# A change to a kernel

A Trainium2 kernel in raw Bass. Each change is traced through the code before it is run; then its result is given, and at the end why.

## The inputs

From the reference program:

~~~python
D_MODEL = 1024
BATCH = 1
SEQ = 256
DEPTH = 2
N_MIXERS = 4
D_FF = 2816
MEM_LEN = 256
X_HEADS = 4
X_HEAD_DIM = 128
X_WIDTH = X_HEADS * X_HEAD_DIM
POOL_WINDOWS = (2, 4, 8, 16)
POOL_GROUPS = len(POOL_WINDOWS)
POOL_GROUP_DIM = D_MODEL // POOL_GROUPS
DIFF_HEAD_DIM = 64
DIFF_HEADS = D_MODEL // (2 * DIFF_HEAD_DIM)
DIFF_QK = DIFF_HEADS * 2 * DIFF_HEAD_DIM
DIFF_V = DIFF_HEADS * 2 * DIFF_HEAD_DIM
Q_BLOCK = 128
MLSTM_HEADS = 4
MLSTM_HEAD_DIM = D_MODEL // MLSTM_HEADS
MLSTM_CONV = 4
MLSTM_CHUNK = 64
GLA_HEADS = 4
GLA_KEY_DIM = D_MODEL // 2 // GLA_HEADS
GLA_VALUE_DIM = D_MODEL // GLA_HEADS
GLA_GATE_RANK = 16
GLA_TAU = 16.0
GLA_CHUNK = 64
NORM_EPS = 1e-6
SUBLN_EPS = 1e-5
POOL_IN = D_MODEL + X_WIDTH
DIFF_IN = 2 * DIFF_QK + DIFF_V + X_WIDTH
MLSTM_IN = 4 * D_MODEL + 2 * MLSTM_HEADS + X_WIDTH
GLA_IN = 2 * GLA_HEADS * GLA_KEY_DIM + 2 * D_MODEL + GLA_GATE_RANK + X_WIDTH
MIX_OUT = D_MODEL + X_WIDTH
DEPTH_2 = 1
HEAD_DIM = 64
MOBA_HEADS = 8
def setup_inputs(seed=0):
    out = dict(first_inputs(seed))
    for name, value in second_inputs(seed + 1).items():
        if name != "x":
            out[name + "_2"] = value
    return out
def setup_inputs(seed=0):
    import zlib
    import numpy as np
    out = dict(_drawn_inputs(seed))
    spreads = {}
    factors = {'mem_norm_g': 6.435,
     'b_ada_2': 3.271,
     'norm_attn_2': 6.142,
     'norm_ffn_2': 6.134,
     'norm_final_2': 2.776}
    for name, (base, spread) in spreads.items():
        noise = np.random.default_rng([zlib.crc32(name.encode()), seed]).standard_normal(out[name].shape)
        drawn = base * np.exp(spread * noise) if base else spread * noise
        out[name] = __import__('jax').numpy.asarray(drawn.astype(out[name].dtype))
    for name, factor in factors.items():
        out[name] = (out[name] * factor).astype(out[name].dtype)
    return out
~~~

## The kernel

This version passes the check below. Parts that the changes do not touch are left out, as marked.

~~~python
import math
import concourse.bass as bass
from concourse import mybir
from contextlib import ExitStack
F32 = mybir.dt.float32
F32R = mybir.dt.float32r
I32 = mybir.dt.int32
U32 = mybir.dt.uint32
ALU = mybir.AluOpType
ACT = mybir.ActivationFunctionType
AX = mybir.AxisListType
D = 1024
# ... lines 13 to 21 left out
NG = 4
EARLY = 10
GROUPS = 128 // NG
# ... lines 25 to 28 left out
def program(nc, a, out):
# ... lines 30 to 38 left out
    cols = sb("cols", [128, 104])
# ... lines 40 to 51 left out
    WH = sb("WH", [128, 2, 2048], F32R, stage_a)
    WL = sb("WL", [128, 2, 2048], F32R, stage_a)
# ... lines 54 to 72 left out
    def turn(n):
        return sum(ring(m) == ring(n) for m in range(n + 1))
# ... lines 75 to 148 left out
    CHOSEN = {**{4 * h - 4: (0, h) for h in range(2, 8)}, **{26 + 2 * h: (1, h) for h in range(8)}}
    ALL_CALLS = [(0, 0), (0, 1)] + list(CHOSEN.values())
    CALL_AT = {n: c + 2 for c, n in enumerate(CHOSEN)}
    SORTED = {**{4 * h - 6: (0, h) for h in range(2, 8)}, **{5 + 4 * h: (1, h) for h in range(8)}}
    V_AFTER = {2: (0,), 3: (1,), 4: (2, 3), 5: (4, 5), 6: (6, 7), 7: (8,)}
    U_AFTER = {1: (0,), 2: (1,), 3: (2, 3), 4: (4, 5), 5: (6, 7), 6: (8,), 7: (9,)}
    skin = view(MX + 6144, 16, 128)
    skw = view(MX + 6144, 2, 128)
    candw = view(MX + 6144, 256)
    hot = view(MX + 6144, 16, 16)
    gfin = view(MX + 6144, D)
    eidx = view(MX + 8192, 256).bitcast(I32)
    gate = view(MX + 8448, 2, 8, 16)
    gatec = view(MX + 8448, 256)
# ... lines 163 to 169 stand in the diff
        on_ready on_hi on_lo ik_sq ik_ss ik_std ik_ready idx_products idx_relu idx_summed masked_ready iota_ready pen_ready bias_landed
        sk_landed sk_tr sk_ready htok_tr htok_ready htok_moved sk_scores s_ready gdiff_ready gexp_ready gate_ready
        index_ready dots_ready gelu_ready coef_ready diag_ready v_used g2_diag g2_tr g2_ready gfin_landed
        update_done shifted_ready sqs_ready rstd_made xf_ready fss_ready fstd_ready y_ready stored peer_free""".split()
    S = {n: sem(n) for n in names}
    raw_landed = [sem("raw_landed0"), sem("raw_landed1")]
    uv_landed = [[sem(f"uv_landed{g}{i}") for i in range(NG)] for g in range(4)]
    b_landed = [sem("b_landed0"), sem("b_landed1")]
    def kview(w):
        return w.rearrange("(k p) n -> p k n", p=128)
    chunks = []
    def raw(slot, kind, h, part):
        r = WR[:, slot, :]
        if kind == "cols":
            return r.rearrange("p (k n) -> p k n", k=KT)[:, 4 * part:4 * part + 4, h * 256:h * 256 + 256]
        n = 512 if kind == "group" else 1024
        return r[:, (2 * h + part) * n:(2 * h + part + 1) * n]
    def raw_dst(slot, kind, part):
        r = WR[:, slot, :]
        if kind in ("cols", "pair"):
            return r.rearrange("p (k n) -> p k n", k=KT)[:, :, part * 256:part * 256 + 256]
        return r[:, part * 2048:part * 2048 + 2048].rearrange("p (k n) -> p k n", k=2)
    def split_view(buf, u, kind, part):
        n = 512 if kind == "group" else 1024
        b = buf[:, u, part * n:part * n + n]
        return b.rearrange("p (k n) -> p k n", k=4) if kind == "cols" else b
# ... lines 196 to 201 left out
    def phase(name, add):
        c0 = len(chunks)
        add()
        n = sum(c[1] for c in chunks[c0:])
        phases[name] = dict(U=state["U"], C=c0, n=n, nc=len(chunks) - c0)
        state["U"] += n
    def cols_phase(name, w, starts, index=False):
        def add():
            if index:
                chunks.append(("cols", 2, [kview(w)[:, :, 3072:3328]], "index"))
            for i in range(0, len(starts), 2):
                chunks.append(("cols", 2, [kview(w)[:, :, n0:n0 + 256] for n0 in starts[i:i + 2]], None))
# ... lines 214 to 244 left out
    cols_phase("in2", w2, [side + i + part for side in (0, 1536) for i in (0, 256) for part in (0, 512, 1024)],
               index=True)
    phase("out2", lambda: add_rows(a["w_out_2"][0], [0, 2, 4, 6]))
    cols_phase("wq", a["peer_wq_2"][0], range(0, 2048, 256))
    half_of = []
    for c, ch in enumerate(chunks):
        half_of += [(c, h) for h in range(ch[1])]
    last_half = [max(u for u, (cc, _) in enumerate(half_of) if cc == c) for c in range(len(chunks))]
    slot_loads = []
    total = [0, 0]
    for c, ch in enumerate(chunks):
        total[c % 2] += 16 * (4 if ch[3] == "index" else len(ch[2]))
# ... lines 257 to 262 left out
    for name in phases:
        copy_from[name] = at
        at += 128 * sum(COPIES.get(name, ()))
        copies += sum(n > 0 for n in COPIES.get(name, ()))
        if name.startswith("up"):
            at += 4 * 128 * sum(IN_LOOP)
# ... lines 269 to 279 left out
        if name == "pool_in":
            return actH[:, 12:12 + KT], actL[:, 12:12 + KT]
        return hTh, hTl
    def bank0(name):
        return 0 if name in ("in2", "diff_in", "pool_in") else 4
    CHUNKS = FT // 2
    TURNS = dict(up00=0, pool_in=1, up01=2, up10=3, diff_in=4, up11=5, in2=6, wq=7)
    X_FOR = dict(pool_in="down00", up01="pool_out", up10="down01", diff_in="down10", up11="diff_out")
    def turn_bank(name, pair):
        if name.startswith("up"):
            E = phases[name]["E"]
            return P[4 + (E + 2 + pair) % 4] if pair < 2 else P[pair - 2]
        return P[dict(pool_in=(6, 7, 0, 1), diff_in=(4, 5, 6, 7), in2=(4, 5, 6, 7), wq=(0, 1, 2, 3))[name][pair]]
    def turned_tile(t, k):
# ... lines 294 to 299 stand in the diff
    qtok = view(MX + 512, 256)
    def turned(name, k):
        return turn_bank(name, k // 2)[:, (k % 2) * T:(k % 2) * T + T]
    LAM_INIT = 0.8 - 0.6 * math.exp(-0.3 * 1)
    diff_posted = {o: phases["diff_in"]["E"] + j + 1 for j, o in enumerate(DIFF_ORDER)}
    def heads_of(kind):
        if kind in ("mem0", "mem1"):
            l = int(kind[3])
            xq = xq1 if l else xq0
            return [dict(a=ATT[kind] + h, qk=[(xq[:, h], memK[:, l, h])], v=lambda s, h=h: memV[:, l, s, h * 128:h * 128 + 128],
                         scale=128.0 ** -0.5, base=4, rows=(0, 128), tile=8 + h, diff=False) for h in range(4)]
        if kind == "diff":
            return [dict(a=ATT[kind] + h, base=4, diff=True, head=h, need=diff_posted["q%d" % (h // 2)] if h % 2 == 0 else 0,
                         need_k=diff_posted["k%d" % (h // 2)], need_v=diff_posted["v%d" % (h // 2)]) for h in range(8)]
# ... lines 314 to 328 left out
    def dest_in2(j):
        i, part = divmod(j - 2, 3)
        if part == 2:
            return hV[:, :, i * 256:i * 256 + 256]
        return (hQ, hK)[part][:, 2 * i:2 * i + 2]
# ... lines 334 to 357 left out
            self.eng.wait_ge(self.s, self.n)
    @block.sync
    def _(sp):
        sp.dma_start(xt[:], a["x"][0].rearrange("(a p) n -> p a n", p=128)).then_inc(S["x_landed"], 16)
        def vec(w):
            return w.rearrange("(a n) -> a n", n=128)
        loads = [(rows1, 0, a["norm_g"].rearrange("l s (a n) -> (l s a) n", n=128), 48), (rows1, G_MEM, vec(a["mem_norm_g"]), 8),
                 (rows1, G_POOL, vec(a["pool_scale"][0]), 8), (rows1, G_ATT, vec(a["norm_attn_2"][0]), 8),
                 (rows1, G_FFN, vec(a["norm_ffn_2"][0]), 8), (rows1, G_C, vec(a["c_2"][0]), 8),
                 (rows1, G_FIN, vec(a["final_norm_g"]), 8), (rows1, G_DIFF, a["diff_norm_g"], 1),
                 (rows2, 0, vec(a["b_ada_2"][0]), 48)]
        for r, at, src, n in loads:
            sp.dma_start(r[at:at + n, :], src).then_inc(S["rows_landed"], 16)
# ... lines 371 to 377 stand in the diff
                r = WR[:, c % 2, :].rearrange("p (k n) -> p k n", k=KT)
                for at, n0, n in ((256, 3328, 64), (320, 3328, 64), (384, 3392, 4)):
                    sp.dma_start(r[:, :, at:at + n], kview(w2)[:, :, n0:n0 + n]).then_inc(raw_landed[c % 2], 16)
        def raw_dst_of(slot, kind, part):
            if kind == "group":
                return WR[:, slot, part * 1024:part * 1024 + 1024].rearrange("p (k n) -> p k n", k=4)
            return raw_dst(slot, kind, part)
        def copy_rows(at, n):
            for q, table in enumerate((a["peer_u_2"][0], a["peer_v_2"][0])):
                sp.dma_start(uv_rows[bass.ds(at, n), q * D:q * D + D], table[bass.ds(at, n), :]).then_inc(S["uv_copied"], 16)
        def copy_chunk(name, c):
            n = COPIES.get(name, ())
            if c < len(n) and n[c]:
                copy_rows(copy_from[name] + 128 * sum(n[:c]), 128 * n[c])
        def load_up(i, f):
            p = phases[f"up{i}{f}"]
            loop_from = copy_from[f"up{i}{f}"] + 128 * sum(COPIES[f"up{i}{f}"])
            for c in range(3):
                load(p["C"] + c)
                copy_chunk(f"up{i}{f}", c)
                if i == f == 0 and c == 1:
                    sp.dma_start(memin, a["mem"][0].rearrange("(a p) n -> p a n", p=128)).then_inc(S["mem_landed"], 16)
            w = kview(a["ffn_w_up"][i, f])
            with sp.Fori(0, 4) as r:
                for j in range(2):
                    c = 3 + j
                    sp.wait_ge(S["lo_ready"], r * 4 + last_half[p["C"] + c - 2] + 1)
                    for g in range(2):
                        sp.dma_start(raw_dst_of((p["C"] + c) % 2, "pair", g),
                                     w[:, :, bass.ds(r * 512 + (g * FF + c * 256), 256)]).then_inc(raw_landed[(p["C"] + c) % 2], 16)
                    copy_rows(r * (128 * sum(IN_LOOP)) + (loop_from + 128 * sum(IN_LOOP[:j])), 128 * IN_LOOP[j])
# ... lines 409 to 415 left out
        sp.wait_ge(S["index_ready"], len(ALL_CALLS))
        sp.dma_start(gfin, a["norm_final_2"].partition_broadcast(128)).then_inc(S["gfin_landed"], 16)
        for t in range(2):
            for q in range(2):
                sp.wait_ge(S["y_ready"], 2 * t + q + 1)
                sp.dma_start(out[0, t * 128:t * 128 + 128, q * 512:q * 512 + 512], xt[:, t, q * 512:q * 512 + 512])\
                    .then_inc(S["stored"], 16)
        sp.wait_ge(S["stored"], 64)
    @block.gpsimd
    def _(pool):
        chain = Chain(pool, S["pool_chain"])
# ... lines 427 to 446 left out
        def ada_piece(i):
            if 2 <= i < 11:
                pool.wait_ge(S["ada_done"], i - 1)
            for q in range(4):
                at = i * 512 + q * 128
                pool.dma_start(adaW[:], wada[:, :, at:at + 128]).then_inc(S["ada_landed"], 16)
                pool.wait_ge(S["ada_landed"], i * 64 + 16 * q + 16)
# ... lines 454 to 456 left out
                nc.gpsimd.tensor_tensor(ADA_SUMS[i][:, q * 128:q * 128 + 128], adaW[:, 0], adaW[:, 1], ALU.add)\
                    .then_inc(S["ada_sum"], 1)
                pool.wait_ge(S["ada_sum"], 4 * i + q + 1)
# ... lines 460 to 485 left out
        for c in (slice(0, 128), parts[1]):
            nc.gpsimd.tensor_tensor(band[:, :, c], band[:, :, c], ident[:].unsqueeze(1).broadcast_to([128, 4, 128]), ALU.subtract)\
                .then_inc(S["band_ready"], 1)
        ada_piece(3)
        pool.wait_ge(S["x_ready"], X_AFTER["pool_out"])
# ... lines 491 to 519 left out
        pool.dma_start(grow, a["final_norm_g"].partition_broadcast(128)).then_inc(S["grow_landed"], 16)
# ... lines 521 to 530 left out
                pool.wait_ge(S["pen_ready"], 2)
                nc.gpsimd.tensor_tensor(bias2[:, i % 2], bias2[:, i % 2], pen.unsqueeze(1).broadcast_to([128, 2, W2]), ALU.add)\
                    .then_inc(S["bias_ready"], 1)
        def gather(n):
            call = ALL_CALLS.index((n // GROUPS, n % GROUPS * NG // 16))
            pool.wait_ge(S["index_ready"], call + 1)
            if n == EARLY:
                pool.wait_ge(S["half_used"], len(half_of))
            for i in range(NG):
                at = n * NG + i
                if user_before(n) is not None:
                    pool.wait_ge(S["v_used"], NG * user_before(n) + i + 1)
                pool.indirect_dma_start(rows_uv(n)[:, i, :], None, uv_rows,
                                        bass.IndirectOffsetOnAxis(ap=eidx[:, at:at + 1], axis=0)).then_inc(uv_landed[ring(n)][i], 16)
# ... lines 545 to 551 stand in the diff
        mm = nc.tensor.matmul
        def product(o, wh, wl, xh, xl, first, last, skip=False):
            mm(o, wh, xh, start=first, stop=False, skip_group_check=skip)
            mm(o, wh, xl, start=False, stop=False, skip_group_check=skip)
# ... lines 556 to 562 stand in the diff
            if pieces is not None:
                order = [(b, k) for k in range(KT) for b in range(2)]
            for i, (b, k) in enumerate(order):
# ... lines 566 to 572 stand in the diff
                last = product(P[bank0(name) + e][:, b * 256:b * 256 + 256], WH[:, u, c:c + 128], WL[:, u, c:c + 128],
                               xh[:, k], xl[:, k], k == 0 and (b == 0 or pieces is None), k == KT - 1, pieces is not None)
            last.then_inc(S["half_used"], 1)
        def values_half(U, E, name=None):
            u, e = U % 2, bank0(name) - 4 + E % 2
            ah, al = operands(name)
            pe.wait_ge(S["lo_part"], U + 1)
            pe.wait_ge(S["bank_free"], E - 1)
            for t in range(2):
                o = P[4 + e][:, t * 256:t * 256 + 256]
                for k in range(KT):
                    if t == 0 and k == 4:
                        pe.wait_ge(S["lo_ready"], U + 1)
                    w = slice(k * 256, k * 256 + 256)
                    xh, xl = ah[:, k, t * 128:t * 128 + 128], al[:, k, t * 128:t * 128 + 128]
                    mm(o, xh, WH[:, u, w], start=(k == 0), stop=False)
                    mm(o, xh, WL[:, u, w], start=False, stop=False)
                    last = mm(o, xl, WH[:, u, w], start=False, stop=(k == KT - 1))
            last.then_inc(S["half_used"], 1)
        def rows_half(U, kt0, first, last_half, then=None, middle=None, bank3=None):
            pe.wait_ge(S["lo_part"], U + 1)
            def one(kk, q, t):
                k, w = kt0 + kk, slice(kk * 1024 + q * 512, kk * 1024 + q * 512 + 512)
                o, xh, xl = P[2 * t + q][:], actH[:, k, t * 128:t * 128 + 128], actL[:, k, t * 128:t * 128 + 128]
                mm(o, xh, WH[:, U % 2, w], start=first and kk == 0, stop=False)
                mm(o, xh, WL[:, U % 2, w], start=False, stop=False)
                return mm(o, xl, WH[:, U % 2, w], start=False, stop=last_half and kk == 1)
            if last_half:
                pe.wait_ge(S["lo_ready"], U + 1)
# ... lines 602 to 609 left out
            elif bank3:
                for kk in range(2):
                    if kk:
                        pe.wait_ge(S["lo_ready"], U + 1)
# ... lines 614 to 618 left out
            else:
                for kk in range(2):
                    if kk:
                        if middle:
                            middle()
                        pe.wait_ge(S["lo_ready"], U + 1)
# ... lines 625 to 628 left out
        def turn_columns(name, pairs, src=xt):
            for pair in pairs:
                if name in X_FOR:
                    pe.wait_ge(S["x_ready"], X_AFTER[X_FOR[name]] - (2 if pair < 2 else 0))
# ... lines 633 to 646 left out
        def scale_row(n):
            pe.wait_ge(S["rdiag"], n + 1)
            for t in range(2):
                last = mm(P[2][:, t * 128:t * 128 + 128], ones[:], tdiag[:, t], start=True, stop=True)
            last.then_inc(S["row_made"], 1)
        def ada(name, h):
# ... lines 653 to 655 left out
            pe.wait_ge(S["ada_sum"], 4 * i + 4)
            if i == 8:
                pe.wait_ge(S["row_ready"], 2)
# ... lines 659 to 666 left out
        def split_ready(name):
            pe.wait_ge(S["hl_ready"], 4 * (NORMS[name][2] + 1))
        def first_halves(name, n, before=None):
# ... lines 670 to 673 left out
        def up_product(u, e, h, kk, t):
# ... lines 675 to 677 left out
            mm(o, xh, WH[:, u, w], start=(k == 0), stop=False)
            mm(o, xh, WL[:, u, w], start=False, stop=False)
            return mm(o, xl, WH[:, u, w], start=False, stop=(k == KT - 1))
        def first_chunk(name):
            p, m = phases[name], NORMS[name][2]
            U, E = p["U"], p["E"]
            for h in range(2):
                if h == 0:
                    pe.wait_ge(S["bank_free"], E - 2)
                for kk in range(4):
                    if kk % 2 == 0:
                        pe.wait_ge(S["lo_ready" if kk else "lo_part"], U + h + 1)
                        if h == 0 and kk and name in X_FOR:
                            turn_columns(name, (2, 3))
                        pe.wait_ge(S["hl_ready"], 4 * m + 2 * h + kk // 2 + 1)
                    for t in range(2):
                        last = up_product((U + h) % 2, E, h, kk, t)
                        if h and kk == 3 and t == 0:
                            last.then_inc(S["tile_done"], 1)
                last.then_inc(S["half_used"], 1)
        def act_transposes(E, bank):
# ... lines 699 to 702 left out
            last.then_inc(S["act_tr"], 1)
        def up_chunk(U, u, E, e, before):
            pe.wait_ge(S["lo_part"], U + 1)
            for t in range(2):
                pe.wait_ge(S["bank_free"], E + t - 3)
                for kk in range(4):
                    if t == 0 and kk == 2:
                        pe.wait_ge(S["lo_ready"], U + 1)
                    last = up_product(u, e, 0, kk, t)
            last.then_inc(S["half_used"], 1)
            pe.wait_ge(S["lo_part"], U + 2)
            for kk in range(4):
                if kk == 2:
                    pe.wait_ge(S["lo_ready"], U + 2)
                last = up_product(1 - u, e, 1, kk, 0)
            last.then_inc(S["tile_done"], 1)
# ... lines 719 to 722 left out
        def ffn(i, f, then=None, after_first=None, before_down=None):
# ... lines 724 to 728 left out
            def transposes(c, r=0):
                if c >= 2:
                    pe.wait_ge(S["act_lo"], r * 2 + (c0 + c - 1))
# ... lines 732 to 740 left out
            for v in range(p["n"]):
                pe.wait_ge(S["act_lo"], c0 + (CHUNKS if v >= 2 else CHUNKS - 1 if v else CHUNKS - 2))
                if before_down:
                    before_down(v)
                rows_half(p["U"] + v, 2 * v, v == 0, v == FT // 2 - 1, then,
                          bank3=None if v else lambda: pe.wait_ge(S["act_lo"], c0 + CHUNKS - 1))
# ... lines 747 to 852 left out
        pe.wait_ge(S["hl_ready"], 4 * NORMS["pool_in"][2] + 4)
# ... lines 854 to 857 left out
        def windows(g):
            pe.wait_ge(S["bank_free"], p["E"] + 3 + g)
            if g == 0:
                pe.wait_ge(S["band_ready"], 2)
                pe.wait_ge(S["row_ready"], 1)
# ... lines 863 to 869 left out
        def mix(g):
            U, E = pg["U"] + g // 2, pg["E"] + g
            pe.wait_ge(S["pool_lo"], g + 1)
            pe.wait_ge(S["lo_ready"], U + 1)
            pe.wait_ge(S["bank_free"], E - 1)
            for b in range(2):
                for c in range(2):
                    w = ((g % 2) * 2 + c) * 256 + b * 128
                    last = product(P[E % 2][:, b * 256:b * 256 + 256], WH[:, U % 2, w:w + 128], WL[:, U % 2, w:w + 128],
# ... lines 879 to 933 left out
        for half_of_rows in range(2):
            pe.wait_ge(S["rows_scaled"], 2 * half_of_rows + 2)
# ... lines 936 to 938 left out
        U, E = p["U"] + 1, p["E"] + 1
        u, o = U % 2, P[bank0("in2") + E % 2]
        pe.wait_ge(S["lo_ready"], U + 1)
        pe.wait_ge(S["bank_free"], E - 1)
        for k in range(KT):
            c = k * 256
            product(o[:, 0:T], WH[:, u, c:c + 128], WL[:, u, c:c + 128], hTh[:, k], hTl[:, k], k == 0, k == KT - 1)
        for t in range(2):
            for k in range(KT):
# ... lines 948 to 950 left out
                mm(ot, xh, WH[:, u, w], start=(k == 0), stop=False)
                mm(ot, xh, WL[:, u, w], start=False, stop=False)
                last = mm(ot, xl, WH[:, u, w], start=False, stop=(k == KT - 1))
# ... lines 954 to 958 left out
        pe.wait_ge(S["g1_diag"], 1)
        for k in range(KT):
            last = mm(P[2 + k // 4][:, (k % 4) * 128:(k % 4) * 128 + 128], ones[:], adaW[:, k], start=True, stop=True)
        last.then_inc(S["g1_tr"], 1)
# ... lines 963 to 1008 left out
        def out2_last():
            U = phases["out2"]["U"] + 3
            pe.wait_ge(S["lo_ready"], U + 1)
            for kk in range(2):
                k = 6 + kk
                pe.wait_ge(S["o_ready"], ATT["moba"] + k + 1)
                for q, t in LAST_ORDER:
                    w = slice(kk * 1024 + q * 512, kk * 1024 + q * 512 + 512)
                    o, xh, xl = P[2 * t + q][:], actH[:, k, t * 128:t * 128 + 128], actL[:, k, t * 128:t * 128 + 128]
                    mm(o, xh, WH[:, U % 2, w], start=False, stop=False)
                    mm(o, xh, WL[:, U % 2, w], start=False, stop=False)
                    last = mm(o, xl, WH[:, U % 2, w], start=False, stop=kk == 1)
# ... lines 1021 to 1024 left out
        for i in range(PAIRS + 1):
# ... lines 1026 to 1034 left out
            if i in OUT2_SLOTS:
                if OUT2_SLOTS[i] == 0:
                    pe.wait_ge(S["bank_free"], p["E"] + 14)
                    pe.wait_ge(S["g1_ready"], 2)
# ... lines 1039 to 1044 left out
        def turn_tile(t):
            for n in range(2):
                pe.wait_ge(S["rows_scaled"], 4 + 2 * t + n + 1)
# ... lines 1048 to 1055 left out
        def rows_of_h(t):
            pe.wait_ge(S["hl_ready"], 32 + 4 * t + 4)
# ... lines 1058 to 1061 left out
        def first_tile():
            U = WQ_U
            pe.wait_ge(S["lo_ready"], U + 1)
            for k in range(KT):
                if k % 2 == 0:
                    pe.wait_ge(S["hl_ready"], 32 + k // 2 + 1)
                w = slice(k * 256, k * 256 + 256)
                xh, xl = hTh[:, k, 0:128], hTl[:, k, 0:128]
                mm(QT[:, 0:256], xh, WH[:, U % 2, w], start=(k == 0), stop=False)
                mm(QT[:, 0:256], xh, WL[:, U % 2, w], start=False, stop=False)
                last = mm(QT[:, 0:256], xl, WH[:, U % 2, w], start=False, stop=(k == KT - 1))
            last.then_inc(S["tile_used"], 1)
            pe.wait_ge(S["qtok_ready"], 1)
            for b in range(2):
                last = nc.tensor.transpose(QT[:, 256 + b * 128:256 + b * 128 + 128], qtok[:, b * 128:b * 128 + 128], ident[:])
            last.then_inc(S["qtok_turned"], 1)
            pe.wait_ge(S["tile_posted"], 1)
            pe.wait_ge(S["sk_ready"], 1)
            pe.wait_ge(S["x_ready"], X_AFTER["out2"])
            scores_of(0, 0).then_inc(S["first_scores"], 1)
# ... lines 1082 to 1087 left out
        pe.wait_ge(S["x_ready"], X_AFTER["out2"] - 3)
# ... lines 1089 to 1108 left out
        def experts(n, r=0):
            t = n // GROUPS
            pe.wait_ge(S["diag_ready"], r * 4 + (n + 1))
            for i in range(NG):
                for q in range(2):
                    last = mm(P[2 * t + q][:], diag[:, n % 2, i], rows_uv(n)[:, i, D + q * 512:D + q * 512 + 512],
                              start=n % GROUPS == 0 and i == 0, stop=n % GROUPS == GROUPS - 1 and i == NG - 1, skip_group_check=True)
# ... lines 1116 to 1133 left out
        for n in range(EARLY, GROUPS + 8):
            experts(n)
        with pe.Fori(0, GROUPS // 4 - 3) as r:
            for n in range(GROUPS + 8, GROUPS + 12):
                experts(n, r)
        for n in range(2 * GROUPS - 4, 2 * GROUPS):
            experts(n)
    @block.scalar
    def _(act):
        copy = ACT.Copy
        def split(U):
            if U >= len(half_of):
                return
            c, h = half_of[U]
            kind = chunks[c][0]
            if U >= 2:
                act.wait_ge(S["half_used"], U - 1)
            act.wait_ge(raw_landed[c % 2], slot_loads[c])
            for part in range(2):
                nc.scalar.activation(split_view(WH, U % 2, kind, part), raw(c % 2, kind, h, part), copy)\
                    .then_inc(S["hi_ready" if part else "hi_part"], 1)
        def split_loop(U, r):
            c, h = half_of[U]
            act.wait_ge(S["half_used"], r * 4 + (U - 1))
            act.wait_ge(raw_landed[c % 2], r * 32 + slot_loads[c])
            for part in range(2):
                nc.scalar.activation(split_view(WH, U % 2, "pair", part), raw(c % 2, "pair", h, part), copy)\
                    .then_inc(S["hi_ready" if part else "hi_part"], 1)
        def late_norm(name):
            n, gain, m = NORMS[name]
            i, xh = TURNS[name], operands(name)[0]
            def high(q):
                act.wait_ge(S["x_tr"], 4 * i + q + 1)
                for k in (2 * q, 2 * q + 1):
                    last = nc.scalar.activation(xh[:, k], turned(name, k), copy, scale=cols[:, gain + k:gain + k + 1])
                last.then_inc(S["hh_ready"], 1)
            def square(t):
                last = nc.scalar.activation(sqj[:, t], xt[:, t], ACT.Square, accum_out=ssum[:, t:t + 1])
                if t:
                    last.then_inc(S["sum_ready"], 1)
# ... lines 1174 to 1178 left out
            if name in X_FOR:
                act.wait_ge(S["x_ready"], X_AFTER[X_FOR[name]])
# ... lines 1181 to 1190 left out
            act.wait_ge(S["sum_ready"], i + 1)
            nc.scalar.activation(rtok, ssum, ACT.Sqrt, bias=eps[:, 0:1], scale=1.0 / D).then_inc(S["std_ready"], 1)
        def scale_row(n):
            act.wait_ge(S["row_made"], n + 1)
            nc.scalar.activation(rstd[:], P[2][:, 0:T], copy).then_inc(S["row_ready"], 1)
# ... lines 1196 to 1199 left out
        def gate_silu(E, e, t):
            if t == 0 or e >= 2:
                act.wait_ge(S["bank_free"], E + t - 1)
            nc.scalar.activation(SIL[:, t], P[4 + (e + t) % 4][:, 0:T], ACT.Silu, scale=rtok[:, t:t + 1]).then_inc(S["sil_ready"], 1)
        def hi_act(c, bank, tiles):
            act.wait_ge(S["act_tr"], c + 1)
            nc.scalar.activation(tiles, bank[:], copy).then_inc(S["act_hi"], 1)
        def ffn(i, f, between=None):
# ... lines 1208 to 1213 left out
            def step(c):
                split(U + 2 * c + 2)
                act.wait_ge(S["tile_done"], c0 + c + 1)
# ... lines 1217 to 1227 left out
            with act.Fori(0, 4) as r:
                for c in (1, 2):
                    split_loop(U + 2 * c + 2, r)
                    act.wait_ge(S["tile_done"], r * 2 + (c0 + c + 1))
# ... lines 1232 to 1309 left out
        def silu_c():
            nc.scalar.activation(silc[:], cols[:, G_C:G_C + KT], ACT.Silu).then_inc(S["silc_ready"], 1)
        def mem_norm(v):
# ... lines 1313 to 1322 left out
            if v in (6, 7):
                if v == 6:
                    act.wait_ge(S["half_used"], phases["down00"]["U"])
                for q in (2 * v - 12, 2 * v - 11):
                    act.wait_ge(S["hn_ready"], q + 1)
                    nc.scalar.activation(hTh[:, 2 * q:2 * q + 2], NT[:, 2 * q:2 * q + 2], copy).then_inc(S["hh_ready"], 1)
        ffn(0, 0, mem_norm)
        act.wait_ge(S["hl_ready"], 8)
# ... lines 1331 to 1374 left out
        def subnorm_hi(b):
            for r, bank in enumerate(SUB_BANKS[b]):
                h = 4 * b + 2 * r
                act.wait_ge(S["oss_ready"], h // 2 + 1)
                nc.scalar.activation(actH[:, h:h + 2].rearrange("p a b -> p (a b)"), P[bank][:], copy, scale=cols[:, 97:98])\
# ... lines 1380 to 1402 left out
        for n, (q, t) in enumerate(QUARTERS):
            c = slice(q * 512, q * 512 + 512)
            act.wait_ge(S["x_ready"], X_AFTER["down11"] - 3 + n)
            nc.scalar.activation(sqj[:, t, c], xt[:, t, c], ACT.Square, accum_out=fsums[:, 0, q, t:t + 1])
            act.wait_ge(S["xg_ready"], n + 1)
            last = nc.scalar.activation(xgj[:, t, c], xg[:, t, c], ACT.Square, accum_out=fsums[:, 1, q, t:t + 1])
        last.then_inc(S["fin_sums"], 1)
        act.wait_ge(S["fin_m"], 1)
# ... lines 1411 to 1413 left out
        def shifted_high(name, gains, shift):
            for q in range(4):
# ... lines 1416 to 1419 left out
                last.then_inc(S["hh_ready"], 1)
# ... lines 1421 to 1431 left out
        last.then_inc(S["g1_diag"], 1)
# ... lines 1433 to 1440 left out
        act.wait_ge(S["g1_tr"], 1)
        for q in range(2):
            nc.scalar.activation(g1row[:, q * 512:q * 512 + 512], P[2 + q][:], copy).then_inc(S["g1_ready"], 1)
# ... lines 1444 to 1490 left out
        def squares(t):
            for q in range(2):
                act.wait_ge(S["x_ready"], X_AFTER["out2"] - 3 + 2 * t + q)
                last = nc.scalar.activation(gsqj[:, q], xt[:, t, q * 512:q * 512 + 512], ACT.Square,
                                            accum_out=tk[:, 8 + 2 * t + q:9 + 2 * t + q])
            last.then_inc(S["fin_sums"], 1)
        def tile_std(t):
            act.wait_ge(S["fin_m"], 2 + t)
# ... lines 1499 to 1502 left out
        def tile_high(t):
            for q in range(4):
# ... lines 1505 to 1508 left out
                last.then_inc(S["hh_ready"], 1)
# ... lines 1510 to 1515 left out
        act.wait_ge(S["tile_used"], 1)
        nc.scalar.activation(qtok, QT[:, 0:256], copy).then_inc(S["qtok_ready"], 1)
        act.wait_ge(S["qtok_turned"], 1)
        nc.scalar.activation(pQ[:, 0, :, 0:128], QT[:, 256:512].rearrange("p (a b) -> p a b", a=2), copy).then_inc(S["tile_posted"], 1)
        act.wait_ge(S["first_scores"], 1)
        nc.scalar.activation(sks[0][:, 0:2].rearrange("p a b -> p (a b)"), P[2][:, 0:256], copy).then_inc(S["first_out"], 1)
        split(WQ_U + 1)
# ... lines 1523 to 1587 left out
        for n in range(EARLY, GROUPS + 12):
# ... lines 1589 to 1591 left out
            if n == GROUPS + 3:
                variance(0)
        with act.Fori(0, GROUPS // 4 - 3) as r:
            for n in range(GROUPS + 12, GROUPS + 16):
# ... lines 1596 to 1598 left out
    def _(dve):
        chain = Chain(dve, S["dve_chain"])
        tt, ts, stt = nc.vector.tensor_tensor, nc.vector.tensor_scalar, nc.vector.scalar_tensor_tensor
        def split(U):
            if U >= len(half_of):
                return
            c, h = half_of[U]
            kind = chunks[c][0]
            for part in range(2):
                dve.wait_ge(S["hi_ready" if part else "hi_part"], U + 1)
                tt(split_view(WL, U % 2, kind, part), raw(c % 2, kind, h, part), split_view(WH, U % 2, kind, part).bitcast(F32), ALU.subtract)\
                    .then_inc(S["lo_ready" if part else "lo_part"], 1)
        def split_part(U, part):
            c, h = half_of[U]
            kind = chunks[c][0]
            dve.wait_ge(S["hi_ready" if part else "hi_part"], U + 1)
            tt(split_view(WL, U % 2, kind, part), raw(c % 2, kind, h, part), split_view(WH, U % 2, kind, part).bitcast(F32), ALU.subtract)\
                .then_inc(S["lo_ready" if part else "lo_part"], 1)
        def split_loop(U, r):
            c, h = half_of[U]
            for part in range(2):
                dve.wait_ge(S["hi_ready" if part else "hi_part"], r * 4 + (U + 1))
                tt(split_view(WL, U % 2, "pair", part), raw(c % 2, "pair", h, part), split_view(WH, U % 2, "pair", part).bitcast(F32),
                   ALU.subtract).then_inc(S["lo_ready" if part else "lo_part"], 1)
        def shifted_low(name, gains, shift):
            m = NORMS[name][2]
            for q in range(4):
                dve.wait_ge(S["hh_ready"], 4 * m + q + 1)
# ... lines 1627 to 1631 left out
                tt(hTl[:, 2 * q:2 * q + 2], NT[:, 2 * q:2 * q + 2], hTh[:, 2 * q:2 * q + 2].bitcast(F32), ALU.subtract)\
                    .then_inc(S["hl_ready"], 1)
        def token_scales(r):
            tt(tdiag, ident[:].unsqueeze(1).broadcast_to([128, 2, 128]), r.unsqueeze(2).broadcast_to([128, 2, 128]), ALU.mult)\
                .then_inc(S["rdiag"], 1)
        def col(at):
            return lambda k: cols[:, at + k:at + k + 1]
        def late_lo(name, q):
            _, gain, m = NORMS[name]
            xh, xl = operands(name)
            dve.wait_ge(S["hh_ready"], 4 * m + q + 1)
            for k in (2 * q, 2 * q + 1):
                last = stt(xl[:, k], turned(name, k), cols[:, gain + k:gain + k + 1], xh[:, k].bitcast(F32), ALU.mult, ALU.subtract)
            last.then_inc(S["hl_ready"], 1)
# ... lines 1646 to 1651 left out
        def post_scaled(U, E, dst, bank=4):
# ... lines 1653 to 1655 left out
        def post_values(U, E, dst, bank=4):
# ... lines 1657 to 1660 left out
        def post_copy(U, E, dst, bank=4):
# ... lines 1662 to 1674 left out
        def add_update(U, gain, after=None):
            n = 3 * len(updates)
            updates.append(U)
            def update(q, t):
# ... lines 1679 to 1689 left out
                last.then_inc(S["x_ready"], 1)
            if after == "final":
                for i, (q, t) in enumerate(QUARTERS):
                    update(q, t)
                    dve.wait_ge(S["x_ready"], X_AFTER["down11"] - 3 + i)
                    if i == 0:
                        dve.wait_ge(S["grow_landed"], 16)
                    c = slice(q * 512, q * 512 + 512)
                    tt(xg[:, t, c], xt[:, t, c], grow[:, c], ALU.mult).then_inc(S["xg_ready"], 1)
# ... lines 1699 to 1726 left out
        def ffn(i, f, after=None, between=None):
            p = phases[f"up{i}{f}"]
            U, E, c0 = p["U"], p["E"], CHUNKS * (2 * i + f)
            def product(n, e, t, c):
                dve.wait_ge(S["sil_ready"], n + t + 1)
                if t == 0:
                    dve.wait_ge(S["act_tr"], c)
                stt(PRD[:, t], P[4 + (e + t) % 4][:, T:2 * T], rtok[:, t:t + 1], SIL[:, t], ALU.mult, ALU.mult).then_inc(S["bank_free"], 1)
            def lo_act(c, bank, lo, hi):
                dve.wait_ge(S["act_hi"], c + 1)
                tt(lo, bank[:], hi.bitcast(F32), ALU.subtract).then_inc(S["act_lo"], 1)
# ... lines 1738 to 1748 left out
            for t in range(2):
                dve.wait_ge(S["sil_ready"], 2 * c0 + t + 1)
                if c0 and t == 0:
                    dve.wait_ge(S["act_tr"], c0)
# ... lines 1753 to 1772 left out
        def mix_lo(g):
            dve.wait_ge(S["mix_hi"], g + 1)
            tt(actL[:, 2 * g:2 * g + 2], ptmp[:, 2 * g:2 * g + 2], actH[:, 2 * g:2 * g + 2].bitcast(F32), ALU.subtract)\
# ... lines 1776 to 1795 left out
        def choose(t, h):
# ... lines 1797 to 1804 left out
            tt(gate[:, t, h], gs[:, h], gs[:, h, 0:1].broadcast_to([128, 16]), ALU.subtract).then_inc(S["gdiff_ready"], 1)
# ... lines 1806 to 1824 left out
        def attention(units, dense, late=lambda i: None):
# ... lines 1826 to 1862 left out
            def result(x):
# ... lines 1864 to 1867 left out
                tt(actL[r0:r1, x["tile"]], P[x["base"] + 3][r0:r1, 0:T], actH[r0:r1, x["tile"]].bitcast(F32), ALU.subtract)\
# ... lines 1869 to 1882 left out
        nc.vector.tensor_copy(cols[:, 0:97], P[2][:, 0:97]).then_inc(S["cols_ready"], 1)
# ... lines 1884 to 1898 left out
        def mem_norm(v):
# ... lines 1900 to 1906 left out
            if v in (5, 6):
                for k in range(4 * v - 20, 4 * v - 16):
                    last = stt(NT[:, k], memT[:, k], cols[:, G_MEM + k:G_MEM + k + 1], rstd[:], ALU.mult, ALU.mult)
                    if k % 2:
                        last.then_inc(S["hn_ready"], 1)
            if v in (7, 8):
                for q in (2 * v - 14, 2 * v - 13):
                    dve.wait_ge(S["hh_ready"], 4 * NORMS["mem"][2] + q + 1)
                    tt(hTl[:, 2 * q:2 * q + 2], NT[:, 2 * q:2 * q + 2], hTh[:, 2 * q:2 * q + 2].bitcast(F32), ALU.subtract)\
                        .then_inc(S["hl_ready"], 1)
# ... lines 1917 to 1925 left out
        dve.wait_ge(S["row_ready"], 1)
# ... lines 1927 to 1932 left out
        def pooled_lo(g):
            dve.wait_ge(S["pool_hi"], g + 1)
            tt(hTl[:, 2 * g:2 * g + 2].rearrange("p a b -> p (a b)"), P[2 + g % 2][:],
               hTh[:, 2 * g:2 * g + 2].rearrange("p a b -> p (a b)").bitcast(F32), ALU.subtract).then_inc(S["pool_lo"], 1)
        def mixed(g):
# ... lines 1938 to 1942 left out
            for b in range(2):
                k = 2 * g + b
                last = ts(ptmp[:, k], P[(pg["E"] + g) % 2][:, b * T:b * T + T], cols[:, G_POOL + k:G_POOL + k + 1], None, ALU.mult)
# ... lines 1946 to 1983 left out
        chain(tt(small[:, 4:5], small[:, 3:4], small[:, 2:3], ALU.subtract))
        chain(ts(small[:, 5:6], small[:, 4:5], -LAM_INIT, None, ALU.add))
        chain(ts(cols[:, 97:98], cols[:, G_DIFF:G_DIFF + 1], 1.0 - LAM_INIT, None, ALU.mult))
        p = phases["diff_in"]
        def half_diff(j):
            p = phases["diff_in"]
            if j == 0:
                split(p["U"] + 2)
                dve.wait_ge(S["row_ready"], 2)
# ... lines 1993 to 2005 left out
        def subnorm_lo(b):
            for r, bank in enumerate(SUB_BANKS[b]):
                h = 4 * b + 2 * r
                dve.wait_ge(S["on_hi"], h // 2 + 1)
                stt(actL[:, h:h + 2].rearrange("p a b -> p (a b)"), P[bank][:], cols[:, 97:98],
                    actH[:, h:h + 2].rearrange("p a b -> p (a b)").bitcast(F32), ALU.mult, ALU.subtract).then_inc(S["on_lo"], 1)
# ... lines 2012 to 2027 left out
        def row_gains(v):
            if v == 3:
                dve.wait_ge(S["mod_ready"], 12)
                for j, (g, sc) in enumerate(((G_ATT, 8), (G_FFN, 32))):
                    last = stt(gmod[:, 8 * j:8 * j + 8], modc[:, sc:sc + 8], 1.0, cols[:, g:g + 8], ALU.add, ALU.mult)
# ... lines 2033 to 2036 left out
        dve.wait_ge(S["fin_sums"], 1)
        chain(tt(fboth, fsums[:, :, 0], fsums[:, :, 1], ALU.add))
        chain(ts(tk[:, 6:8], tk[:, 0:2], EPS / D, EPS * EPS, ALU.mult, ALU.add))
        stt(tk[:, 8:10], tk[:, 4:6], 1.0 / D, tk[:, 6:8], ALU.mult, ALU.add).then_inc(S["fin_m"], 1)
        dve.wait_ge(S["std_ready"], NORMS["final"][0] + 1)
        chain(nc.vector.reciprocal(tk[:, 10:12], tk[:, 10:12]))
        for q in range(2):
            for t in range(2):
                c = slice(q * 512, q * 512 + 512)
                ts(xgj[:, t, c], xg[:, t, c], tk[:, 10 + t:11 + t], None, ALU.mult).then_inc(S["rows_scaled"], 1)
# ... lines 2047 to 2051 left out
        for t in range(2):
            ts(xt[:, t], xg[:, t], tk[:, 12 + t:13 + t], None, ALU.mult).then_inc(S["x_ready"], 2)
# ... lines 2054 to 2113 left out
        def pair_result(i):
            dve.wait_ge(S["o_hi"], 8 + i + 1)
            tt(actL[:, i], P[7][:, T:2 * T], actH[:, i].bitcast(F32), ALU.subtract).then_inc(S["o_ready"], 1)
        pair_logits(0)
        for i in range(PAIRS + 1):
# ... lines 2119 to 2128 left out
            if i == PAIRS:
                split_part(WQ_U, 0)
# ... lines 2131 to 2137 left out
        dve.wait_ge(S["g1_ready"], 2)
        split_part(WQ_U, 1)
        def last_update(i):
# ... lines 2141 to 2143 left out
            else:
                dve.wait_ge(S["half_used"], WQ_U)
            x, tmp = xt[:, t, q * 512:q * 512 + 512], gtmp[:, i]
            chain(tt(tmp, P[2 * t + q][:], g1row[:, q * 512:q * 512 + 512], ALU.mult))
            tt(x, x, tmp, ALU.add).then_inc(S["x_ready"], 1)
        def tile_sum(t):
            dve.wait_ge(S["fin_sums"], 2 + t)
            tt(tk[:, t:t + 1], tk[:, 8 + 2 * t:9 + 2 * t], tk[:, 9 + 2 * t:10 + 2 * t], ALU.add).then_inc(S["fin_m"], 1)
        def tile_rows(t):
            dve.wait_ge(S["std_ready"], NORMS["wq"][0] + 1 + t)
            chain(nc.vector.reciprocal(tk[:, 4 + t:5 + t], tk[:, 4 + t:5 + t]))
            for q in range(2):
                c = slice(q * 512, q * 512 + 512)
                ts(xgj[:, t, c], xt[:, t, c], tk[:, 4 + t:5 + t], None, ALU.mult).then_inc(S["rows_scaled"], 1)
        def tile_low(t):
            m = 4 * NORMS["wq"][2] + 4 * t
            c = slice(t * 128, t * 128 + 128)
            for q in range(4):
                dve.wait_ge(S["hh_ready"], m + q + 1)
# ... lines 2163 to 2166 left out
                tt(hTl[:, 2 * q:2 * q + 2, c], rows_t[t][:, 2 * q:2 * q + 2], hTh[:, 2 * q:2 * q + 2, c].bitcast(F32), ALU.subtract)\
                    .then_inc(S["hl_ready"], 1)
# ... lines 2169 to 2177 left out
        def experts(n, r=0):
# ... lines 2179 to 2181 left out
            for i in range(NG):
                dve.wait_ge(uv_landed[ring(n)][i], r * 16 + 16 * turn(n))
                last = nc.vector.tensor_tensor_reduce(out=u[:, i, 0:D], in0=u[:, i, 0:D], in1=HTOK[n // GROUPS], scale=1.0, scalar=0.0,
# ... lines 2185 to 2190 left out
            tt(coef8[:, g], gel8[:, g], gt, ALU.mult).then_inc(S["coef_ready"], 1)
        def sort_and_choose(n):
            if n - 1 in CALL_AT:
                gates(CALL_AT[n - 1])
            if n in SORTED:
                subkeys(*SORTED[n])
            if n in CALL_AT:
                choose(*ALL_CALLS[CALL_AT[n]])
        for j in range(p["n"]):
            if j >= 4:
                dve.wait_ge(S["sk_scores"], j - 3)
            if j == 0:
                dve.wait_ge(S["first_out"], 1)
                subkeys(0, 0)
# ... lines 2205 to 2217 stand in the diff
            if j == 3:
                gates(1)
            for n in U_AFTER.get(j, ()):
                experts(n)
                sort_and_choose(n)
            if j == 1:
                subkeys(0, 1)
            if j == 2:
                choose(0, 1)
        def add_experts(t):
            dve.wait_ge(S["v_used"], NG * (t * GROUPS + GROUPS))
            if t:
                dve.wait_ge(S["fss_ready"], 3)
            for q in range(2):
# ... lines 2232 to 2240 left out
        for n in range(EARLY, GROUPS + 12):
            if n == GROUPS:
# ... lines 2243 to 2246 left out
            if n == GROUPS + 3:
                add_experts(0)
            if n == GROUPS + 11:
                dve.wait_ge(S["gfin_landed"], 16)
                finish(0)
        with dve.Fori(0, GROUPS // 4 - 3) as r:
            for n in range(GROUPS + 12, GROUPS + 16):
# ... lines 2254 to 2274 left out
~~~

## The check

Each version is built for the chip and then run in the instruction-level simulator with its race detector on. The run must end, and the outputs must be finite and agree with the reference within bounds. A version can fail by a data race, a semaphore race, a deadlock, NaN or inf, wrong values, a read of memory that it has not written, or a refusal by the build. The simulator fills memory that was never written with NaN and refuses most reads of bytes that still belong to an earlier tile. The race detector takes semaphore waits and drains, with what follows from them, as order. Queue order serves between TensorE's matmuls and transposes, except in the row-tile case below; on another engine it does not order a compute instruction's write after an earlier compute instruction's read, whatever the distance. It also counts as data races, when nothing orders them, two engines on one PSUM bank and 32-partition quadrant, reads included; two matmuls from different row tiles of one tiling mode into one bank and quadrant; and two Pool instructions in which different Q7 cores both read or both write the same 16 partitions, the cores being counted from each operand's start partition. A wait on an engine's compute instruction covers its earlier compute instructions. Most reads of SBUF or PSUM bytes last written under another tensor's name are refused, padding included.

## Change 1, to the kernel above

~~~diff
--- before.py
+++ after.py
@@ -163,7 +163,7 @@
     G_NORM, G_MEM, G_POOL, G_ATT, G_FFN, G_C, G_FIN, G_DIFF = 0, 48, 56, 64, 72, 80, 88, 96
     names = """x_landed mem_landed rows_landed rel_spread rel_landed rel_stored iden_ready const_ready x_tr mem_tr mem_in
         cols_tr cols_ready silc_ready hi_ready lo_ready half_used bank_free sq_ready ss_ready std_ready
-        hn_ready hh_ready hl_ready sil_ready tile_done hi_part lo_part act_tr act_hi act_lo x_ready sum_ready rdiag row_made row_ready rows_scaled tile_used qtok_ready qtok_turned tile_posted first_scores first_out grow_landed xg_ready fin_sums fin_m g1_diag g1_tr g1_ready uv_copied dve_chain pool_chain ada_landed ada_sum
+        hn_ready hh_ready hl_ready sil_ready tile_done hi_part lo_part act_tr act_hi act_lo x_ready sum_ready rdiag row_made row_ready rows_scaled pool_part pool_low tile_used qtok_ready qtok_turned tile_posted first_scores first_out grow_landed xg_ready fin_sums fin_m g1_diag g1_tr g1_ready uv_copied dve_chain pool_chain ada_landed ada_sum
         ada_done mod_ready gmod_ready lam_landed lam_ready lam_exp neglam_ready inv_ready pad_ready band_ready band_done pool_hi pool_lo
         group_done mix_hi mix_lo score_done logits_ready neg_max exp_done rsum_ready prob_ready
         diffp_ready tr_done pt_ready o_done o_hi o_ready bias_ready dist_ready osq_ready oss_ready ostd_ready
@@ -294,6 +294,9 @@
         return P[TILE_BANKS[t][k // 2]][:, (k % 2) * 128:(k % 2) * 128 + 128]
     LAST_ORDER = [(0, 0), (1, 0), (0, 1), (1, 1)]
     WQ_U, WQ_E = phases["wq"]["U"], phases["wq"]["E"]
+    POOL_HALVES = (WQ_U + 1, WQ_U + 2)
+    def by_vector(U):
+        return U + 1 - sum(n <= U for n in POOL_HALVES)
     TILE_BANKS = [(6, 7, 4, 5), (0, 1, 3, 4 + (WQ_E + 1) % 2)]
     QT = P[1]
     rows_t = [view(MX + 1024, KT, 128), view(1024, KT, 128)]
@@ -371,7 +374,12 @@
         def load(c):
             kind, n, parts, special = chunks[c]
             if c >= 2:
-                sp.wait_ge(S["lo_ready"], last_half[c - 2] + 1)
+                U = last_half[c - 2]
+                for n in (U - 1, U):
+                    if n in POOL_HALVES:
+                        sp.wait_ge(S["pool_low"], POOL_HALVES.index(n) + 1)
+                if U not in POOL_HALVES:
+                    sp.wait_ge(S["lo_ready"], by_vector(U))
             for q, src in enumerate(parts):
                 sp.dma_start(raw_dst_of(c % 2, kind, q), src).then_inc(raw_landed[c % 2], 16)
             if special == "index":
@@ -545,7 +553,18 @@
         nc.gpsimd.iota(iota16, pattern=[[1, 16]], base=0, channel_multiplier=0,
                        allow_small_or_imprecise_dtypes=True).then_inc(S["iota_ready"], 1)
         pool.wait_ge(S["uv_copied"], UV_COPIED)
-        for n in range(2 * GROUPS):
+        def low_parts(U):
+            c, h = half_of[U]
+            for part in range(2):
+                pool.wait_ge(S["hi_ready" if part else "hi_part"], U + 1)
+                nc.gpsimd.tensor_tensor(split_view(WL, U % 2, "cols", part), raw(c % 2, "cols", h, part),
+                                        split_view(WH, U % 2, "cols", part).bitcast(F32), ALU.subtract)\
+                    .then_inc(S["pool_low" if part else "pool_part"], 1)
+        low_parts(WQ_U + 1)
+        for n in range(2):
+            gather(n)
+        low_parts(WQ_U + 2)
+        for n in range(2, 2 * GROUPS):
             gather(n)
     @block.tensor
     def _(pe):
@@ -556,7 +575,10 @@
             return mm(o, wl, xh, start=False, stop=last, skip_group_check=skip)
         def cols_half(U, u, E, e, wait_bank=True, pieces=None, between=None, name=None):
             xh, xl = operands(name)
-            pe.wait_ge(S["lo_part"], U + 1)
+            if U in POOL_HALVES:
+                pe.wait_ge(S["pool_part"], POOL_HALVES.index(U) + 1)
+            else:
+                pe.wait_ge(S["lo_part"], by_vector(U))
             if wait_bank:
                 pe.wait_ge(S["bank_free"], E - 1)
             order = [(b, k) for b in range(2) for k in range(KT)]
@@ -566,7 +588,10 @@
                 if i == (KT if pieces is None else 4) and between:
                     between()
                 if i == (4 if pieces is None else 8):
-                    pe.wait_ge(S["lo_ready"], U + 1)
+                    if U in POOL_HALVES:
+                        pe.wait_ge(S["pool_low"], POOL_HALVES.index(U) + 1)
+                    else:
+                        pe.wait_ge(S["lo_ready"], by_vector(U))
                 if pieces is not None and i % 4 == 0:
                     pe.wait_ge(S["hl_ready"], 4 * pieces + k // 2 + 1)
                 c = k * 256 + b * 128
@@ -2205,13 +2230,12 @@
                 dve.wait_ge(S["iota_ready"], 1)
                 choose(0, 0)
                 tile_low(1)
-                split(p["U"] + 1)
                 dve.wait_ge(S["half_used"], p["U"] + 1)
                 nc.vector.tensor_copy(pQ[:, 0, :, 128:256], P[4 + p["E"] % 2][:].rearrange("p (a b) -> p a b", a=2)[:, :, 128:256])\
                     .then_inc(S["bank_free"], 1)
             else:
                 post_copy(p["U"] + j, p["E"] + j, pQ[:, j % 4])
-            split(p["U"] + j + 2)
+                split(p["U"] + j + 2)
             if j == 1:
                 dve.wait_ge(S["htok_tr"], 2)
                 gates(0)
~~~

### Trace

1. Hunks in order.
   - Names: adds `pool_part` and `pool_low`.
   - Constants: `POOL_HALVES = (WQ_U + 1, WQ_U + 2)` and `by_vector`.
   - SP `load`: new waits before a raw slot of `WR` is overwritten.
   - Pool: `low_parts` reads `WR` and `WH` and writes `WL`, once before gathers 0 and 1 and once after them.
   - PE `cols_half`: both low-part waits choose a semaphore by half.
   - Vector loop: `split(p["U"] + 1)` is gone, and `split(p["U"] + j + 2)` runs only for j >= 1.

2. Are all halves still split exactly once? `wq` has 8 starts, so 4 chunks and 8 halves, WQ_U to WQ_U+7, and it is the last phase. Vector does WQ_U by `split_part(WQ_U, 0)` and `split_part(WQ_U, 1)`. At j=0 it does none. At j=1 it does WQ_U+3, at j=3 WQ_U+5, at j=5 WQ_U+7. At j=6 and 7 `if U >= len(half_of): return`. Pool does WQ_U+1 and WQ_U+2. Each half is covered once.

3. Do the counts agree? After WQ_U, `lo_ready` is WQ_U+1. WQ_U+3 raises it to WQ_U+2, and `by_vector(WQ_U+3)` = WQ_U+4-2 = WQ_U+2. The last, WQ_U+7, gives WQ_U+6 both ways. For any U <= WQ_U the sum is 0 and the old count stands, the looped up phases included. `first_tile` waits `lo_ready` for WQ_U+1, still the right value. `pool_part` and `pool_low` reach 1, then 2, from one engine in a fixed order. Each semaphore keeps a single incrementing engine, so no wait can be met by a different increment.

4. Could Pool write `WL` while PE still reads the slot? WQ_U+1 reuses the slot of WQ_U-1. `low_parts` waits `hi_part` at WQ_U+2. ACT made that increment after `act.wait_ge(S["half_used"], U - 1)`, here WQ_U, which is PE's completion of WQ_U-1. PE had itself waited for Vector's write of that half, so the write after write is ordered too. For WQ_U+2 the ACT wait is `half_used` >= WQ_U+1, met at the end of half j=0, both token tiles included. The second part waits `hi_ready` likewise. The chain holds for both halves.

5. Is Pool's raw input safe? ACT waited `raw_landed` before its high parts, and Pool waits on those. The literal `"cols"` matches the kind of the `wq` chunks. All operands are SBUF over 128 partitions, so the Pool ban on PSUM is not touched, and core k works on the same sixteen partitions in every operand. The Trainium skill, on the GPSIMD engine, warns that consecutive Pool instructions are no barrier between cores; the two parts write disjoint columns, and neither reads the other's output. Output dtype F32R on Pool: the skill pages state no rule against it, and Pool runs `tensor_tensor` already, though whether on F32R is not printed. The subtraction is fp32 elementwise work. This point remains a small risk.

6. SP: does `load(C+2)` omit something? Here U = WQ_U+1 and the loop tests WQ_U and WQ_U+1. Only `pool_low` >= 1 is waited for; since U is in `POOL_HALVES`, there is no `lo_ready` wait at all. Yet the slot's first half, WQ_U, was read by Vector. Can the DMA race that read? `pool_low` = 1 follows Pool's wait on `hi_ready` at WQ_U+2. ACT issues `split(WQ_U + 1)` after `act.wait_ge(S["first_scores"], 1)`. PE increments that in `first_tile`, after `pe.wait_ge(S["lo_ready"], U + 1)` with U = WQ_U. That is the completion of Vector's second part, and it covers the first. The missing wait is supplied indirectly, so no race opens here.

7. `load(C+3)`: U = WQ_U+3. n = WQ_U+2 gives `pool_low` >= 2, and U itself gives `lo_ready` >= WQ_U+2. Both readers are covered. `load(C)` and `load(C+1)` use last halves below WQ_U and are unchanged.

8. What did PE learn from the removed Vector split? `lo_part` for WQ_U+1 used to follow `tile_low(1)` on Vector. That matters for `hTl` and for bank 4+(WQ_E+1)%2, which `TILE_BANKS[1]` shares with the output of half 1. `bank_free` >= WQ_E does not obviously cover tile 1's readers. However, half 0 of the second tile must consume `hTl` columns 128 to 255 first, and `rows_of_h(1)` waits `hl_ready` >= 40, which is the end of `tile_low(1)`. Vector itself finishes `tile_low(1)` before `dve.wait_ge(S["half_used"], p["U"] + 1)`. The exact PE lines for tile 1 are left out; the printed waits point to order being kept, since those products need `hl_ready`.

9. What did Vector learn from its removed splits? They gave order after ACT's high parts. At j=0 Vector now goes from `tile_low(1)` to the wait on `half_used`, then writes `pQ[:, 0, :, 128:256]`. The bank read is protected by `half_used`. ACT's `pQ[:, 0, :, 0:128]` is disjoint. At j=1 `post_copy` is followed by `split(WQ_U+3)`, which restores order after ACT. No newly exposed write is visible.

10. Deadlock through Pool's program order? `low_parts(WQ_U+1)` needs ACT's split, which needs `first_scores`; no gather stands in that path. Gathers 0 and 1 both map to call 0 and need `index_ready` >= 1, from `choose(0, 0)` at j=0. That needs `first_out` and `iota_ready`; iota is issued on Pool before `low_parts`. Then `low_parts(WQ_U+2)` needs `half_used` >= WQ_U+1, which the j=0 work supplies. PE half 2 then runs. Vector at j=1 runs `experts(0)`, whose gather is already issued. `experts(1)` at j=2 has gather 1 issued as well; gather 2 is needed at j=3 and comes after `low_parts`. No cycle forms here. Whether `user_before(0)` or `user_before(1)` is None is not printed, but those gathers were first on the queue already.

11. The remaining cycle candidate: Pool waits `UV_COPIED` before `low_parts`, and SP's `load(C+2)` now waits on Pool. If table copies were queued on SP after `load(C+2)`, each would wait for the other. The SP lines and `COPIES` are left out. The printed copies belong to the up phases, and experts want the rows from j=1. Nothing shown places a copy that late.

12. Does gather 10 overwrite staging memory too early? It waits `half_used` = all halves, and PE's last use of each half implies the low parts, Pool's included. Semaphores total about 155 of the 256 on the core, of which some are reserved.

13. Weighing: counts, slots and raw reuse all close. The riskiest access is the DMA of `load(C+2)` over raw half WQ_U, closed by ACT's `first_scores` wait and PE's `lo_ready` wait in `first_tile`. What is left is the unseen placement of the copies and the F32R output on Pool. The forecast is that the version will pass.

Verdict before the run: it passes the check (chance of passing: 82 in 100).

### Result

The version passed the check. It also gave the right result on a Trainium2 chip.

## Why change 1 passed

A near version failed with a semaphore race:

~~~text
SemaphoreRace: DVE (I-13239) increments semaphore 127:lo_part from 195 to 196 and is not ordered after PE (I-8526)'s wait for it >= 195, which can be met by Pool (I-1357) (incremented it to 195) and also by this update: on hardware the wait may pass after either.
~~~

From that version to this one:

~~~diff
--- before.py
+++ after.py
@@ -164,5 +164,5 @@
     names = """x_landed mem_landed rows_landed rel_spread rel_landed rel_stored iden_ready const_ready x_tr mem_tr mem_in
         cols_tr cols_ready silc_ready hi_ready lo_ready half_used bank_free sq_ready ss_ready std_ready
-        hn_ready hh_ready hl_ready sil_ready tile_done hi_part lo_part act_tr act_hi act_lo x_ready sum_ready rdiag row_made row_ready rows_scaled tile_used qtok_ready qtok_turned tile_posted first_scores first_out grow_landed xg_ready fin_sums fin_m g1_diag g1_tr g1_ready uv_copied dve_chain pool_chain ada_landed ada_sum
+        hn_ready hh_ready hl_ready sil_ready tile_done hi_part lo_part act_tr act_hi act_lo x_ready sum_ready rdiag row_made row_ready rows_scaled pool_part pool_low tile_used qtok_ready qtok_turned tile_posted first_scores first_out grow_landed xg_ready fin_sums fin_m g1_diag g1_tr g1_ready uv_copied dve_chain pool_chain ada_landed ada_sum
         ada_done mod_ready gmod_ready lam_landed lam_ready lam_exp neglam_ready inv_ready pad_ready band_ready band_done pool_hi pool_lo
         group_done mix_hi mix_lo score_done logits_ready neg_max exp_done rsum_ready prob_ready
@@ -295,4 +295,7 @@
     LAST_ORDER = [(0, 0), (1, 0), (0, 1), (1, 1)]
     WQ_U, WQ_E = phases["wq"]["U"], phases["wq"]["E"]
+    POOL_HALVES = (WQ_U + 1, WQ_U + 2)
+    def by_vector(U):
+        return U + 1 - sum(n <= U for n in POOL_HALVES)
     TILE_BANKS = [(6, 7, 4, 5), (0, 1, 3, 4 + (WQ_E + 1) % 2)]
     QT = P[1]
@@ -372,5 +375,10 @@
             kind, n, parts, special = chunks[c]
             if c >= 2:
-                sp.wait_ge(S["lo_ready"], last_half[c - 2] + 1)
+                U = last_half[c - 2]
+                for n in (U - 1, U):
+                    if n in POOL_HALVES:
+                        sp.wait_ge(S["pool_low"], POOL_HALVES.index(n) + 1)
+                if U not in POOL_HALVES:
+                    sp.wait_ge(S["lo_ready"], by_vector(U))
             for q, src in enumerate(parts):
                 sp.dma_start(raw_dst_of(c % 2, kind, q), src).then_inc(raw_landed[c % 2], 16)
@@ -552,5 +560,5 @@
                 nc.gpsimd.tensor_tensor(split_view(WL, U % 2, "cols", part), raw(c % 2, "cols", h, part),
                                         split_view(WH, U % 2, "cols", part).bitcast(F32), ALU.subtract)\
-                    .then_inc(S["lo_ready" if part else "lo_part"], 1)
+                    .then_inc(S["pool_low" if part else "pool_part"], 1)
         low_parts(WQ_U + 1)
         for n in range(2):
@@ -568,5 +576,8 @@
         def cols_half(U, u, E, e, wait_bank=True, pieces=None, between=None, name=None):
             xh, xl = operands(name)
-            pe.wait_ge(S["lo_part"], U + 1)
+            if U in POOL_HALVES:
+                pe.wait_ge(S["pool_part"], POOL_HALVES.index(U) + 1)
+            else:
+                pe.wait_ge(S["lo_part"], by_vector(U))
             if wait_bank:
                 pe.wait_ge(S["bank_free"], E - 1)
@@ -578,5 +589,8 @@
                     between()
                 if i == (4 if pieces is None else 8):
-                    pe.wait_ge(S["lo_ready"], U + 1)
+                    if U in POOL_HALVES:
+                        pe.wait_ge(S["pool_low"], POOL_HALVES.index(U) + 1)
+                    else:
+                        pe.wait_ge(S["lo_ready"], by_vector(U))
                 if pieces is not None and i % 4 == 0:
                     pe.wait_ge(S["hl_ready"], 4 * pieces + k // 2 + 1)
~~~

The easiest place to break was the hand-over of low parts between two producers. In the near version Pool's `low_parts` incremented `lo_ready` and `lo_part`, which Vector's `split` also increments.

The message has PE waiting for `lo_part` >= 195. Pool raises it to 195 and DVE raises it to 196. The halves are likely `WQ_U + 2` (Pool) and `WQ_U + 3` (Vector).

Vector's increment for `WQ_U + 3` needs only `hi_part`. ACT gives that after `act.wait_ge(S["half_used"], U - 1)`, which is PE's end of `WQ_U + 1`. Nothing puts it after PE's wait for `WQ_U + 2` or after Pool's increment for that half, so Vector's +1 could stand in for Pool's, and PE could read `WL` before Pool wrote it.

Here `.then_inc(S["pool_low" if part else "pool_part"], 1)` gives Pool its own pair. PE picks the semaphore by `if U in POOL_HALVES`, and `by_vector(U)` takes Pool's halves out of Vector's count. Each of the four then has one incrementing engine.

The rule behind the message: an increment that a wait did not count, but that could also meet it, must be ordered after that wait or after the increments that the wait counted.

The raw slot is safe too. For `last_half` = `WQ_U + 1`, `load` waits only for `pool_low`. Vector's read of half `WQ_U` is ordered through PE's `lo_ready` wait in `first_tile`, `first_scores`, ACT's high part and Pool.

The trace in hindsight. The forecast was right. Step 3 decided it: one incrementing engine for each semaphore, with counts that agree. It did not work out how a shared semaphore would break, and step 13 ranked the raw-slot DMA of step 6 as the riskiest access instead.

Step 2's list is incomplete: Vector also splits `WQ_U + 4` at j=2 and `WQ_U + 6` at j=4.

Steps 8, 10 and 11 rested partly on left-out lines: PE's tile 1 reads, `user_before`, and where the table copies stand. The passing check settles those for this version. It and the chip result also settle step 5's doubt about an F32R output on Pool.

To carry over. When part of a counted producer's work moves to another engine, check that no increment by one engine can meet a wait meant for the other's; if the moved part gets its own semaphore, recount every wait on the old one and every reuse of the source buffer.
